# A change to a kernel

A Trainium2 kernel in Tile for eight cores. Each change is traced through the code before it is run; then its result is given, and at the end why.

## The inputs

From the reference program:

~~~python
D_MODEL = 1024
BATCH = 1
SEQ = 256
DEPTH = 2
CHUNK = 64
Q_BLOCK = 128
EPS = 1e-6
A_HEADS = 8
A_NOPE = 64
A_ROPE = 32
A_VDIM = 64
A_QLORA = 256
A_KVLORA = 128
ROPE_THETA = 10000.0
B_HEADS = 4
B_DIM = 64
POOL_WINDOWS = (2, 4, 8, 16)
POOL_CH = 64
A_WIDTH = A_HEADS * A_VDIM
B_WIDTH = B_HEADS * B_DIM
C_WIDTH = len(POOL_WINDOWS) * POOL_CH
D_MIX = A_WIDTH + B_WIDTH + C_WIDTH
A_IN = A_QLORA + A_KVLORA + A_ROPE
B_IN = 3 * B_WIDTH
D_IN = A_IN + B_IN + C_WIDTH
N_GROUPS = 4
EXPERTS_PER_GROUP = 8
TOP_K_INNER = 2
D_EXPERT = 256
kernel_name = 'hybrid_mla_stickbreak_pool_hmoe'
_drawn_inputs = setup_float32
def setup_float32(seed: int = 0) -> dict:
    key = jax.random.key(0)
    ks = jax.random.split(key, 20)
    L, D = DEPTH, D_MODEL
    def nrm(k, shape, fan_in):
        return jax.random.normal(k, shape, jnp.float32) * (fan_in ** -0.5)
    def gain(k, shape):
        return 1.0 + 0.02 * jax.random.normal(k, shape, jnp.float32)
    return {
        'x': jax.random.normal(ks[0], (BATCH, SEQ, D), jnp.float32),
        'norm1_g': gain(ks[1], (L, D)),
        'w_in': nrm(ks[2], (L, D, D_IN), D),
        'q_norm_g': gain(ks[3], (L, A_QLORA)),
        'w_uq': nrm(ks[4], (L, A_QLORA, A_HEADS * (A_NOPE + A_ROPE)), A_QLORA),
        'kv_norm_g': gain(ks[5], (L, A_KVLORA)),
        'w_ukv': nrm(ks[6], (L, A_KVLORA, A_HEADS * (A_NOPE + A_VDIM)), A_KVLORA),
        'pool_w': nrm(ks[7], (L, len(POOL_WINDOWS), POOL_CH, POOL_CH), POOL_CH),
        'pool_scale': gain(ks[8], (L, C_WIDTH)),
        'w_out': nrm(ks[9], (L, D_MIX, D), D_MIX),
        'norm2_g': gain(ks[10], (L, D)),
        'w_group': nrm(ks[11], (L, D, N_GROUPS), D),
        'b_group': 0.01 * jax.random.normal(ks[12], (L, N_GROUPS), jnp.float32),
        'w_expert': nrm(ks[13], (L, D, N_GROUPS * EXPERTS_PER_GROUP), D),
        'b_expert': 0.01 * jax.random.normal(ks[14], (L, N_GROUPS * EXPERTS_PER_GROUP), jnp.float32),
        'w_gate': nrm(ks[15], (L, N_GROUPS, EXPERTS_PER_GROUP, D, D_EXPERT), D),
        'w_up': nrm(ks[16], (L, N_GROUPS, EXPERTS_PER_GROUP, D, D_EXPERT), D),
        'w_down': nrm(ks[17], (L, N_GROUPS, EXPERTS_PER_GROUP, D_EXPERT, D), D_EXPERT),
        'final_g': gain(ks[18], (D,)),
    }
def setup_float32(seed=0):
    import zlib
    import numpy as np
    out = dict(_drawn_inputs(seed))
    spreads = {}
    factors = {'q_norm_g': 8.0, 'kv_norm_g': 2.823, 'b_group': 3.026, 'final_g': 8.481, 'b_expert': 3.218}
    for name, (base, spread) in spreads.items():
        noise = np.random.default_rng([zlib.crc32(name.encode()), seed]).standard_normal(out[name].shape)
        drawn = base * np.exp(spread * noise) if base else spread * noise
        out[name] = __import__('jax').numpy.asarray(drawn.astype(out[name].dtype))
    for name, factor in factors.items():
        out[name] = (out[name] * factor).astype(out[name].dtype)
    return out
def setup_inputs():
    return {k: jnp.asarray(v).astype(jnp.bfloat16) for k, v in setup_float32(0).items()}
~~~

## The kernel

This version passes the check below. Parts that the changes do not touch are left out, as marked.

~~~python
import numpy as np
import concourse.bass as bass
from concourse import mybir
BF = mybir.dt.bfloat16
F16 = mybir.dt.float16
F32 = mybir.dt.float32
U16 = mybir.dt.uint16
ALU = mybir.AluOpType
ACT = mybir.ActivationFunctionType
AX = mybir.AxisListType
ALLC = ("core_a", "core_b", "hbm")
G8 = [list(range(8))]
EPS = 1e-6
BIG = 60000.0
def input_shard_spec():
    return {
        "w_uq": (None, None, ALLC),
        "w_ukv": (None, None, ALLC),
        "w_out": (None, None, ALLC),
        "pool_scale": (None, ALLC),
# ... lines 21 to 28 left out
for _n, _w in (("ident", 128), ("nident", 128), ("ident_big", 128), ("mneg", 128), ("lneg", 128), ("neg8", 128),
               ("utri", 128), ("ones", 128), ("iota1", 32)):
# ... lines 31 to 33 left out
def _consts():
    p = np.arange(128)[:, None]
    c = np.arange(128)[None, :]
    a = np.zeros((128, C16_W), np.float16)
    def put(n, v):
        a[:, C16[n][0]:C16[n][1]] = v
    put("ident", p == c)
# ... lines 41 to 46 left out
    put("ones", 1.0)
    put("iota1", np.arange(1, 33)[None, :])
    es = ((np.arange(1024)[None, :] // 32) == np.arange(32)[:, None]).astype(np.float16)
    wm = np.zeros((4, 128, 384), np.float16)
    for g, w in enumerate((2, 4, 8, 16)):
        t = np.arange(256)
        full = ((t[None, :] - t[:, None] >= 0) & (t[None, :] - t[:, None] < w)) / np.minimum(t + 1.0, w)[None, :]
        full = full - np.eye(256)
        wm[g, :, 0:256] = full[0:128]
        wm[g, :, 256:384] = full[128:256, 128:256]
    pos = np.arange(256, dtype=np.float32)
    inv = 10000.0 ** (-np.arange(0, 32, 2, dtype=np.float32) / 32)
    ang = inv[:, None] * pos[None, :]
    cos, sin = np.cos(ang), np.sin(ang)
    cs64 = np.concatenate([cos, cos, -sin, sin], 0)
    cs = np.concatenate([cs64, cs64], 0).astype(np.float32)
    slot = np.zeros((128, 4), np.float32)
    slot[:, 0] = np.arange(128) % 32 + 1
    f32c = np.concatenate([cs, slot], 1).astype(np.float32)
    mk = np.zeros((2, 2, 256), np.float32)
    t = np.arange(256)
    mk[0, 0] = -BIG * (t < 64)
    mk[1, 0] = -BIG * ((t >= 128) & (t < 192))
    mk[0, 1] = BIG * ((t >= 64) & (t < 128))
    mk[1, 1] = BIG * (t >= 192)
    return a, es, wm, f32c, mk
def kernel(tc, ins, outs):
    nc = tc.nc
    a16, es_np, wm_np, f32_np, mk_np = _consts()
    c16_d = nc.inline_tensor(a16, name="c16")
    es_d = nc.inline_tensor(es_np, name="es")
# ... lines 78 to 84 stand in the diff
    with tc.sbuf_pool(name="cst", bufs=1) as cp, tc.sbuf_pool(name="wk", bufs=1) as wk, tc.sbuf_pool(name="wp", bufs=6) as wp, \
            tc.psum_pool(name="psa", bufs=5) as ppa, tc.psum_pool(name="psb", bufs=3) as ppb:
        def ps(shape=(128, 512), dt=F32):
            return ppa.tile(list(shape), dt, tag="psa", name="psa")
        def psB(shape=(128, 512), dt=F32):
            return ppb.tile(list(shape), dt, tag="psb", name="psb")
        nc.scalar.preload_act_table_set("natural_log_exp_and_others")
# ... lines 92 to 119 stand in the diff
            pw_ = psB()
            for i in range(n):
                nc.tensor.matmul(pw_[:, 0:cols], warm[:, 0:128], warm[:, 0:cols], start=True, stop=True)
        keep_warm(7)
        pid = nc.sync.partition_id()
# ... lines 125 to 131 stand in the diff
        wrf = [cp.tile([128, 36], F32, name=f"wrf{l}") for l in range(2)]
        pw = [cp.tile([64, 32], BF, name=f"pw{l}") for l in range(2)]
        bias = cp.tile([128, 2, 36], BF, name="bias")
# ... lines 135 to 141 stand in the diff
            if len(bulk) >= 4:
                tc.add_manual_dep(d.ins, bulk[-4], SYNC, reason="bulk pacing")
            bulk.append(d.ins.name)
        def load_attn(l):
            w = ins["w_in"][l].rearrange("(k p) c -> p k c", p=128)
            q = nc.sync.dma_start if l == 0 else bdma
            q(out=wA[l][:, :, 256:416], in_=w[:, :, 256:416]) if l == 0 else q(wA[l][:, :, 256:416], w[:, :, 256:416])
            if l == 0:
                nc.sync.dma_start(out=wA[l][:, :, 0:256], in_=w[:, :, 0:256])
            else:
                bdma(wA[l][:, 0:4, 0:256], w[:, 0:4, 0:256])
                bdma(wA[l][:, 4:8, 0:256], w[:, 4:8, 0:256])
            nc.gpsimd.tensor_copy(wA[l][:, :, 416:432], wA[l][:, :, 400:416])
            nc.gpsimd.tensor_copy(wA[l][:, :, 432:448], wA[l][:, :, 384:400])
            for a, b in ((wA[l][:, :, 448:512], w[:, :, bass.ds(hb * 64 + 416, 64)]),
                         (wA[l][:, :, 512:576], w[:, :, bass.ds(hb * 64 + 672, 64)]),
                         (wA[l][:, :, 576:608], w[:, :, bass.ds(pid * 32 + 928, 32)]),
                         (wA[l][:, :, 608:672], w[:, :, bass.ds(hb * 64 + 1184, 64)])):
                if l == 0:
                    nc.sync.dma_start(out=a, in_=b)
# ... lines 162 to 169 stand in the diff
            eng.dma_start(out=wo[l][0:64], in_=o[0:512].rearrange("(r p) d -> p r d", p=64))
            eng.dma_start(out=wo[l][64:96], in_=o[512:768].rearrange("(r p) d -> p r d", p=32))
            eng.dma_start(out=wo[l][96:128], in_=o[768:1024].rearrange("(r p) d -> p r d", p=32))
            eng.dma_start(out=wr[l][:, 0:32], in_=ins["w_expert"][l])
            eng.dma_start(out=wr[l][:, 32:36], in_=ins["w_group"][l])
        def load_moe(l):
            for e in range(4):
                wgu[l][e] = wp.tile([128, 8, 512], BF, tag="wgu", name=f"wgu{l}{e}")
                for hh in range(2):
                    ks = slice(hh * 4, hh * 4 + 4)
                    bdma(wgu[l][e][:, ks, 0:256], ins["w_gate"][l, 0, e].rearrange("(k p) f -> p k f", p=128)[:, ks])
                    bdma(wgu[l][e][:, ks, 256:512], ins["w_up"][l, 0, e].rearrange("(k p) f -> p k f", p=128)[:, ks])
# ... lines 182 to 204 stand in the diff
        load_small2(1, nc.sync)
# ... lines 206 to 212 stand in the diff
        nc.vector.tensor_copy(g1c[:], gp[:, 0:16])
        def act(o, i, f, **kw):
            return nc.scalar.activation(o, i, f, **kw)
        def rsq(o, i, key, scale=1.0, n=128):
            act(o, i, ACT.Ln, bias=epst[key][0:n, :], scale=scale)
# ... lines 218 to 227 stand in the diff
                for kk in range(2):
                    k = 2 * k2 + kk
                    nc.tensor.transpose(tp[:, kk * 256 + t * 128:kk * 256 + t * 128 + 128], xt[:, t, k * 128:(k + 1) * 128], idb[:])
            for kk in range(2):
                k = 2 * k2 + kk
# ... lines 233 to 254 stand in the diff
                nc.vector.tensor_copy(gsl[:, 0:1], g1c[:, bass.ds(pid_v + 8, 1)])
                nc.vector.tensor_copy(gsl[:, 1:2], gcol[:, bass.ds(pid_v + R_G2, 1)])
# ... lines 257 to 268 stand in the diff
            with tc.collective(replica_groups=G8, shared_outs=[dst], sems=1) as cc:
                (recv,) = cc.sems
# ... lines 271 to 291 stand in the diff
                i = 0
                for xx in parts:
                    for k in range(8):
                        nc.tensor.matmul(p[:, 0:256], wA[l][:, k, c0:c0 + 128], xx[:, k, :], start=(i == 0), stop=(i == n - 1))
# ... lines 296 to 371 stand in the diff
            sT = ps()
            nc.tensor.matmul(sT[:, 0:256], kTl[:, 0:128], qTl[:, 0:256], start=True, stop=False, skip_group_check=True)
            nc.tensor.matmul(sT[:, 256:384], kTl[:, 128:256], qTl[:, 128:256], start=False, stop=False, skip_group_check=True)
            ez = wk.tile([128, 384], F32, name="ez")
            lz = wk.tile([128, 384], F32, name="lz")
            sp = wk.tile([128, 384], F16, name="sp")
            az = wk.tile([128, 384], F16, name="az")
            act(ez[:], z[:, 0:384], ACT.Exp, scale=0.125)
# ... lines 380 to 399 stand in the diff
            dT = wk.tile([64, 256], F16, name="dT")
            nc.vector.tensor_copy(dT[:], pd[0:64, 0:256])
            mixed = wk.tile([128, 256], F16, name="mixed")
# ... lines 403 to 418 stand in the diff
                tpx = ps((128, 1024), BF)
                for t in range(2):
                    nc.tensor.transpose(tpx[:, t * 128:t * 128 + 128], xsl[:, t, :], idb[:])
                nc.vector.tensor_copy(xres[0][:], tpx[:, 0:256])
                nc.scalar.copy(xr16[0][:], tpx[:, 0:256])
            prep_late(l)
            pT2 = ps()
            for r in range(8):
# ... lines 427 to 439 stand in the diff
            pK = psB()
            for t in range(2):
                for r in range(8):
                    nc.tensor.matmul(pK[:, t * 128:t * 128 + 128], every[:, r, t * 128:t * 128 + 128], wo[l][:, r, :], start=(r == 0), stop=False)
                nc.tensor.matmul(pK[:, t * 128:t * 128 + 128], xr16[l][:, t * 128:t * 128 + 128], C("ident"), start=False, stop=True)
# ... lines 445 to 452 stand in the diff
            rsq(rt[:], ls[:, :, 36], "1024")
            lg = wk.tile([128, 2, 36], F32, name="lg")
            gm = wk.tile([128, 2], F32, name="gm")
            pen = wk.tile([128, 2, 4], F32, name="pen")
            elm = wk.tile([128, 2, 32], F32, name="elm")
            top = wk.tile([128, 2, 8], F32, name="top")
            for t in range(2):
                nc.vector.scalar_tensor_tensor(lg[:, t, :], ls[:, t, 0:36], rt[:, t:t + 1], bias[:, l, :], ALU.mult, ALU.add)
            nc.vector.tensor_reduce(gm[:], lg[:, :, 32:36], AX.X, ALU.max)
            for t in range(2):
                nc.vector.tensor_scalar(pen[:, t, :], lg[:, t, 32:36], gm[:, t:t + 1], -1e30, ALU.is_lt, ALU.mult)
            nc.vector.tensor_tensor(elm[:].rearrange("p t (g e) -> p t g e", g=4), lg[:, :, 0:32].rearrange("p t (g e) -> p t g e", g=4),
                                    pen[:].unsqueeze(3).broadcast_to([128, 2, 4, 8]), ALU.add)
            for t in range(2):
                nc.vector.max(top[:, t, :], elm[:, t, :])
            sel = wk.tile([128, 2, 32], F16, name="sel")
            nc.vector.tensor_tensor(sel[:], elm[:], top[:, :, 1:2].broadcast_to([128, 2, 32]), ALU.is_ge)
            pc = ps()
            nc.tensor.matmul(pc[:, 0:32], C("utri"), sel[:, 0, :], start=True, stop=True)
            nc.tensor.matmul(pc[:, 32:64], C("utri"), sel[:, 1, :], start=True, stop=False)
            nc.tensor.matmul(pc[:, 32:64], C("ones"), sel[:, 0, :], start=False, stop=True)
            pos = wk.tile([128, 2, 32], F16, name="pos")
            nc.vector.tensor_tensor(pos[:], pc[:, 0:64].rearrange("p (t e) -> p t e", t=2), sel[:], ALU.mult)
            P = wk.tile([128, 2, 4, 32], F16, name="P")
            for t in range(2):
                nc.vector.tensor_tensor(P[:, t], pos[:, t, bass.ds(pid_v * 4, 4)].unsqueeze(2).broadcast_to([128, 4, 32]),
                                        C("iota1").unsqueeze(1).broadcast_to([128, 4, 32]), ALU.is_equal)
# ... lines 480 to 486 left out
            for t in range(2):
                act(ge[:, t, :], lg[:, t, 32:36], ACT.Exp, bias=negm[:, t, 1:2], accum_out=gs[:, t:t + 1])
                act(ee[:, t, :], elm[:, t, :], ACT.Exp, bias=negm[:, t, 0:1])
                last_exp = act(e2[:, t:t + 1], top[:, t, 1:2], ACT.Exp, bias=negm[:, t, 0:1])
            tl = nc.scalar.preload_act_table_set("silu_and_others")
            if tl is not None:
                tc.add_manual_dep(tl.ins, last_exp.ins.name, NOSYNC, reason="table after the exps")
            ts = wk.tile([128, 8, 128], F16, name="ts")
            for h in range(2):
                pg = ps()
# ... lines 497 to 502 left out
                if h == 0:
                    nc.vector.tensor_tensor(ts[:, 0:4, :], pg[:].rearrange("p (r s) -> p r s", r=4),
                                            gs4.unsqueeze(2).broadcast_to([128, 4, 128]), ALU.mult)
                else:
                    for rr in range(4):
                        act(ts[:, 4 + rr, :], pg[:, rr * 128:rr * 128 + 128], ACT.Copy, scale=gs4[:, rr:rr + 1])
            wsum = wk.tile([128, 2], F32, name="wsum")
            nc.vector.scalar_tensor_tensor(wsum[:], e2[:], 1.0, gs[:], ALU.add, ALU.mult)
            nc.vector.reciprocal(wsum[:], wsum[:])
            cmb = wk.tile([128, 2, 32], F32, name="cmb")
            for t in range(2):
                nc.vector.scalar_tensor_tensor(cmb[:, t, :], ee[:, t, :], wsum[:, t:t + 1], sel[:, t, :], ALU.mult, ALU.mult)
            slr = wk.tile([128, 2, 6], BF, name="slr")
            for t in range(2):
                nc.vector.tensor_copy(slr[:, t, 2:6], cmb[:, t, bass.ds(pid_v * 4, 4)])
            nc.vector.tensor_copy(slr[:, :, 0], rt[:])
            nc.vector.tensor_tensor(slr[:, :, 1], rt[:], slr[:, :, 0], ALU.subtract)
            psl = psB()
            for t in range(2):
                nc.tensor.matmul(psl[:, 0:6], P[:, t].rearrange("p e s -> p (e s)"), slr[:, t, :], start=(t == 0), stop=(t == 1))
# ... lines 523 to 529 stand in the diff
            nc.vector.tensor_tensor(rslot[:, 0:1], rslot[:, 1:2], psl[:, 1:2], ALU.add)
            cslot = wk.tile([128, 1], F32, name="cslot")
            for e in range(4):
# ... lines 533 to 539 stand in the diff
            si = act(sil[:], pgu[:, 0:256], ACT.Silu, scale=rslot[:, 0:1])
            tl = nc.scalar.preload_act_table_set("natural_log_exp_and_others")
            if tl is not None:
                tc.add_manual_dep(tl.ins, si.ins.name, NOSYNC, reason="table after silu")
            hid = wk.tile([128, 256], F16, name="hid")
            nc.vector.scalar_tensor_tensor(hid[:], pgu[:, 256:512], cslot[:], sil[:], ALU.mult, ALU.mult)
            def scat(r2):
                pb = psB()
                for rr in range(2):
                    r = 2 * r2 + rr
                    nc.tensor.matmul(pb[:, rr * 256:rr * 256 + 256], es[:, r * 128:r * 128 + 128], posT[:], start=True, stop=True)
                nc.vector.tensor_scalar(PT[:, 2 * r2:2 * r2 + 2, :].rearrange("p r t -> p (r t)"), pb[:], cf[:, 256:257], None, ALU.is_equal)
            scat_mm = []
            ph = ps((128, 1024), F16)
            for f in range(2):
                nc.tensor.transpose(ph[:, f * 128:f * 128 + 128], hid[:, f * 128:f * 128 + 128], C("ident"))
            hT = wk.tile([128, 2, 128], F16, name="hT")
            nc.vector.tensor_copy(hT[:].rearrange("p f s -> p (f s)"), ph[:, 0:256])
            ysl = wk.tile([128, 8, 128], F16, name="ysl")
            for hh in range(2):
                py = ps()
# ... lines 561 to 563 left out
                                         start=(f == 0), stop=(f == 1), tile_position=(0, 32 * e))
                dst = ysl[:, hh * 4:hh * 4 + 4, :].rearrange("p r d -> p (r d)")
                if hh == 0:
                    nc.vector.tensor_copy(dst, py[:])
                else:
                    nc.scalar.copy(dst, py[:])
            gather(rec[:], ysl[:], "R p S f -> S p R f", how="rearrange")
            for r2 in range(4):
                scat(r2)
            pxx = ps()
            for r in range(8):
                nc.tensor.matmul(pxx[:, 0:256], rec[:, r, :], PT[:, r, :], start=(r == 0), stop=(r == 7))
# ... lines 576 to 582 stand in the diff
            if l == 0:
                nc.vector.tensor_scalar_mul(pay[:, 0:256].bitcast(F16), xm[:], gsl[:, 0:1])
            else:
                fx = wk.tile([128, 256], F16, name="fx")
                nc.vector.tensor_scalar_mul(fx[:], xm[:], gsl[:, 3:4])
                pf = ps((128, 1024), F16)
# ... lines 589 to 595 stand in the diff
            gather(nxt[:], pay[:], "R p f -> S p R f")
            if l == 0:
                nc.scalar.copy(xr16[1][:], xm[:])
            ssq = wk.tile([128, 2], F32, name="ssq")
            nc.vector.tensor_reduce(ssq[:], nxt[:, :, 256:260].bitcast(F32).rearrange("p r t -> p t r"), AX.X, ALU.add)
            hi = nxt[:, :, 0:256].bitcast(F16)
        rf = wk.tile([128, 2], F32, name="rf")
        rsq(rf[:], ssq[:], "1", scale=1.0 / 1024)
        ob = xt
        for t in range(2):
            src = nxt[:, :, t * 128:t * 128 + 128].bitcast(F16)
# ... lines 607 to 609 left out
            else:
                act(dst, src, ACT.Copy, scale=rf[:, t:t + 1])
            (nc.sync, nc.scalar)[t].dma_start(out=out[0, t * 128:t * 128 + 128, :], in_=ob[:, t, :])
~~~

## The check

Each version is built for the chip and then run in the instruction-level simulator with its race detector on. The run must end, and the outputs must be finite and agree with the reference within bounds. A version can fail by a data race, a semaphore race, a deadlock, NaN or inf, wrong values, a read of memory that it has not written, or a refusal by the build. The simulator fills memory that was never written with NaN and refuses most reads of bytes that still belong to an earlier tile. Tile gives a tile its slot at its first write; tiles of one tag take their slots in the order in which the code first writes them, while other ready work may be reordered; a deadlock over slots is found when the kernel is built. The race detector takes semaphore waits and drains, with what follows from them, as order. Queue order serves between TensorE's matmuls and transposes, except in the row-tile case below; on another engine it does not order a compute instruction's write after an earlier compute instruction's read, whatever the distance. It also counts as data races, when nothing orders them, two engines on one PSUM bank and 32-partition quadrant, reads included; two matmuls from different row tiles of one tiling mode into one bank and quadrant; and two Pool instructions in which different Q7 cores both read or both write the same 16 partitions, the cores being counted from each operand's start partition. A wait on an engine's compute instruction covers its earlier compute instructions. Most reads of SBUF or PSUM bytes last written under another tensor's name are refused, padding included.

## Change 1, to the kernel above

~~~diff
--- before.py
+++ after.py
@@ -78,7 +78,8 @@
     wm_d = nc.inline_tensor(wm_np, name="wmt")
     f32_d = nc.inline_tensor(f32_np, name="cf32")
     mk_d = nc.inline_tensor(mk_np, name="mkrows")
-    idh_d = nc.inline_tensor(np.eye(128, dtype=np.float16), name="idh")
+    import ml_dtypes
+    idb_d = nc.inline_tensor(np.eye(128).astype(ml_dtypes.bfloat16), name="idb")
     out = outs[0]
     SYNC = mybir.DependencyInfo(mybir.DependencyClass.Sync, mybir.DependencyReason.DATA)
     NOSYNC = mybir.DependencyInfo(mybir.DependencyClass.NoSync, mybir.DependencyReason.DATA)
@@ -92,28 +93,28 @@
         x = ins["x"]
         xt = cp.tile([128, 2, 1024], BF, name="xt")
         xsl = cp.tile([128, 2, 128], BF, name="xsl")
-        idh = cp.tile([128, 128], F16, name="idh")
         idb = cp.tile([128, 128], BF, name="idb")
         c16 = cp.tile([128, C16_W], F16, name="c16")
         es = cp.tile([32, 1024], F16, name="es")
         cf = cp.tile([128, 260], F32, name="cf")
         rows1 = cp.tile([16, 128], BF, name="rows1")
         rows2 = cp.tile([32, 128], BF, name="rows2")
+        rowsq = cp.tile([8, 128], BF, name="rowsq")
         for t in range(2):
             nc.sync.dma_start(out=xt[:, t, :], in_=x[0, t * 128:(t + 1) * 128, :])
-        nc.scalar.dma_start(out=idh[:], in_=idh_d[:, :])
+        nc.scalar.dma_start(out=idb[:], in_=idb_d[:, :])
         nc.scalar.dma_start(out=rows1[:], in_=ins["norm1_g"].rearrange("l (k p) -> (l k) p", p=128))
         warm = cp.tile([128, 512], BF, name="warm")
         nc.vector.memset(warm[:], 0.0)
         onesf = cp.tile([128, 128], F32, name="onesf")
-        e128 = cp.tile([128, 128], F32, name="e128")
-        e256 = cp.tile([128, 128], F32, name="e256")
+        ec = cp.tile([128, 2, 128], BF, name="ec")
         nc.vector.memset(onesf[:], 1.0)
-        nc.vector.memset(rows2[:], 0.0)
-        nc.gpsimd.memset(e128[:], 128 * EPS / 1024)
-        nc.gpsimd.memset(e256[:], 256 * EPS / 1024)
+        nc.gpsimd.memset(ec[:, 0], EPS * 8 / 1024)
+        nc.gpsimd.memset(ec[:, 1], EPS * 16 / 1024)
+        nc.gpsimd.memset(rowsq[:], 0.0)
+        nc.gpsimd.memset(rows2[:], 0.0)
         epst = {}
-        for key, v in (("1", EPS), ("128", 128 * EPS * EPS), ("256", 256 * EPS * EPS), ("1024", 1024 * EPS)):
+        for key, v in (("1", EPS), ("k", EPS * EPS), ("q", 96 * EPS * EPS), ("1024", 1024 * EPS)):
             epst[key] = cp.tile([128, 1], F32, name=f"eps{key}")
             nc.gpsimd.memset(epst[key][:], v)
         def keep_warm(n, cols=512):
@@ -125,7 +126,7 @@
         pid_v = nc.vector.partition_id()
         hb = nc.sync.snap(pid // 2)
         wA = [cp.tile([128, 8, 672], BF, name=f"wA{l}") for l in range(2)]
-        wuq = [cp.tile([128, 2, 96], BF, name=f"wuq{l}") for l in range(2)]
+        wuq = [cp.tile([128, 2, 128], BF, name=f"wuq{l}") for l in range(2)]
         wukv = [cp.tile([128, 128], BF, name=f"wukv{l}") for l in range(2)]
         wo = [cp.tile([128, 8, 128], BF, name=f"wo{l}") for l in range(2)]
         wr = [cp.tile([128, 36], BF, name=f"wr{l}") for l in range(2)]
@@ -135,7 +136,7 @@
         wgu = [[None] * 4 for l in range(2)]
         wd = [cp.tile([128, 4, 2, 1024], BF, name=f"wd{l}") for l in range(2)]
         wmt = cp.tile([128, 384], F16, name="wmt")
-        qk = cp.tile([98, 2, 256], F32, name="qk")
+        qk = [cp.tile([98, 2, 256], (F32, F16)[l], name=f"qk{l}") for l in range(2)]
         bulk = []
         def bdma(o, i):
             d = nc.sync.dma_start(out=o, in_=i)
@@ -162,8 +163,10 @@
                 else:
                     bdma(a, b)
         def load_small(l, eng):
-            eng.dma_start(out=wuq[l][:], in_=ins["w_uq"][l].rearrange("(k p) c -> p k c", p=128))
+            eng.dma_start(out=wuq[l][:, :, 0:96], in_=ins["w_uq"][l].rearrange("(k p) c -> p k c", p=128))
             eng.dma_start(out=wukv[l][:], in_=ins["w_ukv"][l])
+            nc.gpsimd.tensor_copy(wuq[l][:, :, 96:112], wuq[l][:, :, 80:96])
+            nc.gpsimd.tensor_copy(wuq[l][:, :, 112:128], wuq[l][:, :, 64:80])
         def load_small2(l, eng):
             nc.sync.dma_start(out=pw[l][:], in_=ins["pool_w"][l, bass.ds(hb, 1), :, bass.ds((pid % 2) * 32, 32)].rearrange("a c d -> (a c) d"))
             o = ins["w_out"][l]
@@ -182,23 +185,24 @@
             for e in range(4):
                 for f in range(2):
                     bdma(wd[l][:, e, f], ins["w_down"][l, 0, e, f * 128:f * 128 + 128, :])
+        R_G2, R_GQ, R_GK, R_FIN, R_PS = 0, 16, 20, 22, 30
+        nc.scalar.dma_start(out=rowsq[0:4, :], in_=ins["q_norm_g"].rearrange("l (k p) -> (l k) p", p=128))
+        nc.scalar.dma_start(out=rowsq[4:6, :], in_=ins["kv_norm_g"].rearrange("l (k p) -> (l k) p", p=128))
         load_attn(0)
-        nc.gpsimd.dma_start(out=rows2[0:16, :], in_=ins["norm2_g"].rearrange("l (k p) -> (l k) p", p=128))
-        nc.gpsimd.dma_start(out=rows2[16:20, :], in_=ins["q_norm_g"].rearrange("l (k p) -> (l k) p", p=128))
-        nc.gpsimd.dma_start(out=rows2[20:22, :], in_=ins["kv_norm_g"].rearrange("l (k p) -> (l k) p", p=128))
-        nc.gpsimd.dma_start(out=rows2[22:30, :], in_=ins["final_g"].rearrange("(k p) -> k p", p=128))
-        nc.gpsimd.dma_start(out=rows2[30:32, 0:32], in_=ins["pool_scale"][:, :])
-        R_G2, R_GQ, R_GK, R_FIN, R_PS = 0, 16, 20, 22, 30
-        load_small(0, nc.scalar)
-        nc.scalar.dma_start(out=c16[:], in_=c16_d[:, :])
-        nc.scalar.dma_start(out=cf[:], in_=f32_d[:, :])
-        nc.scalar.dma_start(out=qk[96:98], in_=mk_d[:, :, :])
+        nc.sync.dma_start(out=cf[:], in_=f32_d[:, :])
+        load_small(0, nc.sync)
+        nc.sync.dma_start(out=c16[:], in_=c16_d[:, :])
+        nc.sync.dma_start(out=qk[0][96:98], in_=mk_d[:, :, :])
+        nc.sync.dma_start(out=wmt[:], in_=wm_d[bass.ds(hb, 1)].rearrange("a p c -> (a p) c"))
+        nc.sync.dma_start(out=rows2[0:16, :], in_=ins["norm2_g"].rearrange("l (k p) -> (l k) p", p=128))
+        nc.sync.dma_start(out=rows2[22:30, :], in_=ins["final_g"].rearrange("(k p) -> k p", p=128))
+        nc.sync.dma_start(out=rows2[30:32, 0:32], in_=ins["pool_scale"][:, :])
+        load_small2(0, nc.sync)
         nc.sync.dma_start(out=xsl[:], in_=x[0, :, bass.ds(nc.sync.snap(pid * 128), 128)].rearrange("(t p) d -> p t d", p=128))
-        nc.sync.dma_start(out=wmt[:], in_=wm_d[bass.ds(hb, 1)].rearrange("a p c -> (a p) c"))
-        load_small2(0, nc.sync)
-        nc.gpsimd.dma_start(out=bias[:, :, 0:32], in_=ins["b_expert"][:, :].unsqueeze(0).broadcast_to([128, 2, 32]))
-        nc.gpsimd.dma_start(out=bias[:, :, 32:36], in_=ins["b_group"][:, :].unsqueeze(0).broadcast_to([128, 2, 4]))
-        nc.gpsimd.dma_start(out=es[:], in_=es_d[:, :])
+        nc.sync.dma_start(out=bias[:, :, 0:32], in_=ins["b_expert"][:, :].unsqueeze(0).broadcast_to([128, 2, 32]))
+        nc.sync.dma_start(out=bias[:, :, 32:36], in_=ins["b_group"][:, :].unsqueeze(0).broadcast_to([128, 2, 4]))
+        nc.sync.dma_start(out=es[:], in_=es_d[:, :])
+        nc.gpsimd.dma_start(out=qk[1][96:98], in_=mk_d[:, :, :])
         load_moe(0)
         load_attn(1)
         load_small(1, nc.sync)
@@ -206,7 +210,6 @@
         load_moe(1)
         def C(n, rows=128):
             return c16[0:rows, C16[n][0]:C16[n][1]]
-        nc.vector.tensor_copy(idb[:], idh[:])
         gp = ps((128, 1024), BF)
         nc.tensor.transpose(gp[:, 0:16], rows1[:], idb[0:16, 0:16])
         g1c = cp.tile([128, 16], F32, name="g1c")
@@ -218,10 +221,16 @@
             return act(o, o, ACT.Exp, scale=-0.5)
         xg = cp.tile([128, 8, 256], F16, name="xg0")
         x_all = cp.tile([128, 8, 2, 128], F16, name="x_all")
+        nxt = cp.tile([128, 8, 260], U16, name="nxt")
+        nxt_f = wk.tile([128, 1024], F32, name="nxt_f")[:]
         PT = cp.tile([128, 8, 256], F16, name="PT")
         xl = x_all[:].rearrange("p r t d -> p r (t d)")
         ssq = wk.tile([128, 2], F32, name="ssq")
         junk = PT[:, 0:4, :].rearrange("p r t -> p (r t)")
+        act(junk, xt[:, 0, :], ACT.Square, accum_out=ssq[:, 0:1])
+        junk2 = nxt_f
+        nc.gpsimd.tensor_tensor(junk2, xt[:, 1, :], xt[:, 1, :], ALU.mult)
+        nc.vector.tensor_reduce(ssq[:, 1:2], junk2, AX.X, ALU.add)
         for k2 in range(4):
             tp = ps((128, 1024), BF)
             for t in range(2):
@@ -233,22 +242,14 @@
                 src = tp[:, kk * 256:kk * 256 + 256]
                 act(xg[:, k, :], src, ACT.Copy, scale=g1c[:, k:k + 1])
                 nc.vector.scalar_tensor_tensor(xl[:, k, :], src, g1c[:, k:k + 1], xg[:, k, :], ALU.mult, ALU.subtract)
-        for t in range(2):
-            nc.vector.scalar_tensor_tensor(junk, xt[:, t, :], 1.0, xt[:, t, :], ALU.mult, ALU.mult, accum_out=ssq[:, t:t + 1])
-        gp2 = psB((128, 1024), BF)
-        nc.tensor.transpose(gp2[:, 0:32], rows2[:], idb[0:32, 0:32])
         gcol = cp.tile([128, 32], F32, name="gcol")
-        nc.vector.tensor_copy(gcol[:], gp2[:, 0:32])
+        gcq = cp.tile([128, 8], F32, name="gcq")
         g2x = cp.tile([128, 16], F32, name="g2x")
-        wuqf = [cp.tile([128, 2, 128], F32, name=f"wuqf{l}") for l in range(2)]
-        wukvf = [cp.tile([128, 128], F32, name=f"wukvf{l}") for l in range(2)]
         gsl = cp.tile([128, 4], F32, name="gsl")
-        def prep_small(l):
-            for c in range(2):
-                g = gcol[:, R_GQ + 2 * l + c:R_GQ + 2 * l + c + 1]
-                for a, b, s in ((0, 96, 0), (96, 112, 80), (112, 128, 64)):
-                    nc.vector.tensor_scalar(wuqf[l][:, c, a:b], wuq[l][:, c, s:s + b - a], g, 16.0 * 96 ** -0.5, ALU.mult, ALU.mult)
-            nc.vector.tensor_scalar(wukvf[l][:], wukv[l][:], gcol[:, R_GK + l:R_GK + l + 1], 128 ** 0.5, ALU.mult, ALU.mult)
+        def prep_gains():
+            gp2 = psB((128, 1024), BF)
+            nc.tensor.transpose(gp2[:, 0:32], rows2[:], idb[0:32, 0:32])
+            nc.vector.tensor_copy(gcol[:], gp2[:, 0:32])
         def prep_late(l):
             if l == 0:
                 nc.vector.tensor_scalar_mul(g2x[:], gcol[:, R_G2:R_G2 + 16], 32.0)
@@ -257,12 +258,14 @@
                 nc.vector.tensor_copy(gsl[:, 2:3], gcol[:, bass.ds(pid_v + (R_G2 + 8), 1)])
                 nc.vector.tensor_copy(gsl[:, 3:4], gcol[:, bass.ds(pid_v + R_FIN, 1)])
             nc.vector.tensor_scalar(wrf[l][:], wr[l][:], gsl[:, 1 + l:2 + l], 32.0, ALU.mult, ALU.mult)
+        gq_p = psB((128, 1024), BF)
+        nc.tensor.transpose(gq_p[:, 0:8], rowsq[:], idb[0:8, 0:8])
+        nc.vector.tensor_copy(gcq[:], gq_p[:, 0:8])
         xres = [cp.tile([128, 256], F32, name=f"xres{i}") for i in range(2)]
         xr16 = [cp.tile([128, 256], F16, name="xr16")] * 2
         every = cp.tile([128, 8, 256], F16, name="every")
         lg_all = cp.tile([128, 8, 74], F32, name="lg_all")
         rec = cp.tile([128, 8, 128], F16, name="rec")
-        nxt = cp.tile([128, 8, 260], U16, name="nxt")
         va = cp.tile([128, 2, 128], F16, name="va")
         nc.gpsimd.memset(va[:], 1.0)
         def gather(dst, src, pat, how="repeat"):
@@ -271,21 +274,27 @@
                 inc = cc.remote_dma_broadcast_einops(dst, src, remote_sem=recv, **{how: pat})
                 cc.wait_inc(recv, inc, acquire=[dst])
         ones1 = onesf[:, 0:1]
+        onesbb = cp.tile([128, 128], BF, name="onesbb")
+        onesb = onesbb[:, 0:1]
+        nc.gpsimd.memset(onesbb[:], 1.0)
         hi, lo = xg, xl
         xcur = xres[0]
         for l in range(2):
             dg = wk.tile([128, 2, 128], F32, name="dg")
+            dge = wk.tile([128, 2, 128], BF, name="dge")
+            dgef = dge[:].rearrange("p t c -> p (t c)")
+            rbc = wk.tile([128, 256], F32, name="rbc")
+            rt_tok = wk.tile([128, 2], F32, name="rt_tok")
+            csr = wk.tile([64, 256], F32, name="csr")
             def norms():
                 for t in range(2):
-                    nc.vector.tensor_scalar_mul(dg[:, t, :], idh[:], ssq[:, t:t + 1])
+                    nc.vector.tensor_scalar_mul(dg[:, t, :], idb[:], ssq[:, t:t + 1])
+                nc.gpsimd.tensor_copy(dge[:], dg[:])
                 pr_ = psB()
                 nc.tensor.matmul(pr_[:, 0:256], onesf[:], dg[:].rearrange("p t c -> p (t c)"), start=True, stop=True)
                 rsq(rbc[:], pr_[:, 0:256], "1", scale=1.0 / 1024)
+                nc.gpsimd.tensor_tensor(csr[:], cf[0:64, 0:256], rbc[0:64, :], ALU.mult)
                 rsq(rt_tok[:], ssq[:], "1", scale=1.0 / 1024)
-                nc.gpsimd.tensor_tensor(csr[:], cf[0:64, 0:256], rbc[0:64, :], ALU.mult)
-            rbc = wk.tile([128, 256], F32, name="rbc")
-            rt_tok = wk.tile([128, 2], F32, name="rt_tok")
-            csr = wk.tile([64, 256], F32, name="csr")
             def proj(c0, parts, p=None):
                 p = ps() if p is None else p
                 n = 8 * len(parts)
@@ -296,76 +305,67 @@
                         i += 1
                 return p
             both = (hi, lo) if l == 0 else (hi,)
-            dgf = dg[:].rearrange("p t c -> p (t c)")
-            cq = wk.tile([128, 2, 256], F32, name="cq")
-            ckv = wk.tile([128, 256], F32, name="ckv")
-            sq = wk.tile([128, 3, 256], F32, name="sq")
+            qkl = qk[l]
+            ch = wk.tile([128, 3, 256], F16, name="ch")
+            cl = wk.tile([128, 3, 256], F16, name="cl")
+            sq = wk.tile([128, 3, 256], F16, name="sq")
+            def latent(p, c):
+                g = gcq[:, 4 + l:5 + l] if c == 2 else gcq[:, 2 * l + c:2 * l + c + 1]
+                nc.vector.tensor_scalar_mul(ch[:, c, :], p[:, 0:256], g)
+                act(sq[:, c, :], p[:, 0:256], ACT.Square, scale=0.25)
+                if l == 0:
+                    nc.vector.scalar_tensor_tensor(cl[:, c, :], p[:, 0:256], g, ch[:, c, :], ALU.mult, ALU.subtract)
+            cparts = (ch, cl) if l == 0 else (ch,)
             p = proj(256, both)
             if l == 1:
                 norms()
-            nc.vector.tensor_copy(ckv[:], p[:, 0:256])
-            act(sq[:, 2, :], p[:, 0:256], ACT.Square)
-            p4 = proj(384, both)
+            latent(p, 2)
+            p = proj(0, both)
+            latent(p, 0)
             if l == 0:
                 norms()
-                prep_small(0)
+            p = proj(128, both)
+            latent(p, 1)
+            np_ = len(cparts)
+            pkb = ps()
+            nc.tensor.matmul(pkb[0:64, 0:256], C("ones")[:, 0:64], sq[:, 2, :], start=True, stop=False)
+            nc.tensor.matmul(pkb[0:64, 0:256], ec[:, 0, 0:64], dgef, start=False, stop=True)
+            pk = psB()
+            for i, cc_ in enumerate(cparts):
+                nc.tensor.matmul(pk[0:64, 0:256], wukv[l][:, 0:64], cc_[:, 2, :], start=(i == 0), stop=(i == np_ - 1))
+            rkb = wk.tile([64, 256], F32, name="rkb")
+            rsq(rkb[:], pkb[0:64, 0:256], "k", scale=0.125, n=64)
+            nc.vector.tensor_tensor(qkl[0:64, 1, :], pk[0:64, 0:256], rkb[:], ALU.mult)
+            p4 = proj(384, both)
             bqk = wk.tile([128, 2, 256], F16, name="bqk")
             tmpk = wk.tile([64, 256], F32, name="tmpk")
             nc.vector.tensor_tensor(bqk[64:128, 0, :], p4[64:128, 0:256], rbc[64:128, :], ALU.mult)
             nc.vector.tensor_tensor(tmpk[:], p4[0:64, 0:256], csr[:], ALU.mult)
-            nc.vector.tensor_tensor(qk[64:96, 1, :], tmpk[0:32, :], tmpk[32:64, :], ALU.add)
-            pkb = ps()
-            nc.tensor.matmul(pkb[:, 0:256], onesf[:], sq[:, 2, :], start=True, stop=False)
-            nc.tensor.matmul(pkb[:, 0:256], e128[:], dgf, start=False, stop=True)
+            nc.vector.tensor_tensor(qkl[64:96, 1, :], tmpk[0:32, :], tmpk[32:64, :], ALU.add)
+            pqb = ps()
             for c in range(2):
-                p = proj(c * 128, both)
-                nc.vector.tensor_copy(cq[:, c, :], p[:, 0:256])
-                act(sq[:, c, :], p[:, 0:256], ACT.Square)
-            rkb = wk.tile([64, 256], F32, name="rkb")
-            rsq(rkb[:], pkb[0:64, 0:256], "128", n=64)
-            pk = ps()
-            nc.tensor.matmul(pk[0:64, 0:256], wukvf[l][:, 0:64], ckv[:], start=True, stop=True)
-            pv = psB()
-            for t in range(2):
-                nc.tensor.matmul(pv[:, 128 + t:129 + t], sq[:, 2, t * 128:t * 128 + 128], ones1, start=True, stop=False)
-                nc.tensor.matmul(pv[:, 128 + t:129 + t], dg[:, t, :], e128[:, 0:1], start=False, stop=True)
-                nc.tensor.matmul(pv[:, t * 64:t * 64 + 64], ckv[:, t * 128:t * 128 + 128], wukvf[l][:, 64:128], start=True, stop=True)
-            nc.vector.tensor_tensor(qk[0:64, 1, :], pk[0:64, 0:256], rkb[:], ALU.mult)
-            rk = wk.tile([128, 2], F32, name="rk")
-            rsq(rk[:], pv[:, 128:130], "128")
+                nc.tensor.matmul(pqb[:, 0:256], C("ones"), sq[:, c, :], start=(c == 0), stop=False)
+            nc.tensor.matmul(pqb[:, 0:256], ec[:, 1, :], dgef, start=False, stop=True)
             pq = ps()
             for c in range(2):
-                nc.tensor.matmul(pq[:, 0:256], wuqf[l][:, c, :], cq[:, c, :], start=(c == 0), stop=(c == 1))
-            pqb = ps()
-            for c in range(2):
-                nc.tensor.matmul(pqb[:, 0:256], onesf[:], sq[:, c, :], start=(c == 0), stop=False)
-            nc.tensor.matmul(pqb[:, 0:256], e256[:], dgf, start=False, stop=True)
+                for i, cc_ in enumerate(cparts):
+                    nc.tensor.matmul(pq[:, 0:256], wuq[l][:, c, :], cc_[:, c, :], start=(c == 0 and i == 0), stop=(c == 1 and i == np_ - 1))
             rqb = wk.tile([128, 256], F32, name="rqb")
-            rsq(rqb[:], pqb[:, 0:256], "256")
-            for t in range(2):
-                act(va[:, t, 0:64], pv[:, t * 64:t * 64 + 64], ACT.Copy, scale=rk[:, t:t + 1])
+            rsq(rqb[:], pqb[:, 0:256], "q", scale=6.0)
             tmpq = wk.tile([128, 256], F32, name="tmpq")
             csq = wk.tile([128, 256], F32, name="csq")
-            nc.gpsimd.tensor_tensor(csq[64:128, :], cf[64:128, 0:256], rqb[64:128, :], ALU.mult)
-            nc.vector.tensor_tensor(qk[0:64, 0, :], pq[0:64, 0:256], rqb[0:64, :], ALU.mult)
-            nc.vector.tensor_tensor(tmpq[64:128, :], pq[64:128, 0:256], csq[64:128, :], ALU.mult)
-            nc.vector.tensor_tensor(qk[64:96, 0, :], tmpq[64:96, :], tmpq[96:128, :], ALU.add)
+            nc.vector.tensor_tensor(csq[64:128, :], cf[64:128, 0:256], pq[64:128, 0:256], ALU.mult)
+            nc.vector.tensor_tensor(qkl[0:64, 0, :], pq[0:64, 0:256], rqb[0:64, :], ALU.mult)
+            nc.vector.tensor_tensor(tmpq[64:128, :], csq[64:128, :], rqb[64:128, :], ALU.mult)
+            nc.vector.tensor_tensor(qkl[64:96, 0, :], tmpq[64:96, :], tmpq[96:128, :], ALU.add)
             p5 = proj(512, (hi,), psB())
             nc.vector.tensor_tensor(bqk[64:128, 1, :], p5[0:64, 0:256], rbc[0:64, :], ALU.mult)
-            vu = wk.tile([128, 2, 96], F16, name="vu")
-            pvu = psB()
-            for t in range(2):
-                for k in range(8):
-                    nc.tensor.matmul(pvu[:, t * 96:t * 96 + 96], hi[:, k, t * 128:t * 128 + 128], wA[l][:, k, 576:672],
-                                     start=(k == 0), stop=(k == 7))
-            for t in range(2):
-                act(vu[:, t, :], pvu[:, t * 96:t * 96 + 96], ACT.Copy, scale=rt_tok[:, t:t + 1])
             z = psB()
             nc.tensor.matmul(z[:, 0:256], bqk[64:128, 1, 0:128], bqk[64:128, 0, 0:256], start=True, stop=False, skip_group_check=True)
             nc.tensor.matmul(z[:, 256:384], bqk[64:128, 1, 128:256], bqk[64:128, 0, 128:256], start=False, stop=False, skip_group_check=True)
             nc.tensor.matmul(z[:, 0:128], C("ident_big"), C("mneg"), start=False, stop=False, skip_group_check=True)
             nc.tensor.matmul(z[:, 256:384], C("ident_big"), C("mneg"), start=False, stop=True, skip_group_check=True)
-            qTl, kTl = qk[:, 0, :], qk[:, 1, :]
+            qTl, kTl = qkl[:, 0, :], qkl[:, 1, :]
             sc = ps()
             nc.tensor.matmul(sc[:, 0:128], qTl[:, 0:128], kTl[:, 0:128], start=True, stop=True)
             nc.tensor.matmul(sc[:, 128:384], qTl[:, 128:256], kTl[:, 0:256], start=True, stop=True)
@@ -380,20 +380,39 @@
             nc.vector.tensor_scalar_min(ez[:], ez[:], float(2.0 ** 60))
             act(lz[:], ez[:], ACT.Ln, bias=1.0)
             mx = wk.tile([128, 2], F32, name="mx")
-            dgm = wk.tile([128, 2, 128], F32, name="dgm")
+            dgm = wk.tile([128, 2, 128], BF, name="dgm")
             for t in range(2):
                 a, b = ((0, 128), (128, 384))[t]
                 nc.vector.tensor_reduce(mx[:, t:t + 1], sc[:, a:b], AX.X, ALU.max)
                 nc.vector.tensor_scalar_mul(dgm[:, t, :], C("nident"), mx[:, t:t + 1])
             dgmf = dgm[:].rearrange("p t c -> p (t c)")
-            nc.tensor.matmul(sT[:, 0:256], onesf[:], dgmf, start=False, stop=False, skip_group_check=True)
-            nc.tensor.matmul(sT[:, 256:384], onesf[:], dgmf[:, 128:256], start=False, stop=True, skip_group_check=True)
+            pv = ps()
+            for t in range(2):
+                nc.tensor.matmul(pv[:, 128 + t:129 + t], sq[:, 2, t * 128:t * 128 + 128], C("ones")[:, 0:1], start=True, stop=False)
+                nc.tensor.matmul(pv[:, 128 + t:129 + t], dge[:, t, :], ec[:, 0, 0:1], start=False, stop=True)
+                for i, cc_ in enumerate(cparts):
+                    nc.tensor.matmul(pv[:, t * 64:t * 64 + 64], cc_[:, 2, t * 128:t * 128 + 128], wukv[l][:, 64:128], start=(i == 0), stop=(i == np_ - 1))
+            rk = wk.tile([128, 2], F32, name="rk")
+            rsq(rk[:], pv[:, 128:130], "k", scale=0.125)
+            vu = wk.tile([128, 2, 96], F16, name="vu")
+            pvu = psB()
+            for t in range(2):
+                for k in range(8):
+                    nc.tensor.matmul(pvu[:, t * 96:t * 96 + 96], hi[:, k, t * 128:t * 128 + 128], wA[l][:, k, 576:672],
+                                     start=(k == 0), stop=(k == 7))
+            for t in range(2):
+                nc.vector.tensor_scalar_mul(va[:, t, 0:64], pv[:, t * 64:t * 64 + 64], rk[:, t:t + 1])
+            nc.tensor.matmul(sT[:, 0:256], onesbb[:], dgmf, start=False, stop=False, skip_group_check=True)
+            nc.tensor.matmul(sT[:, 256:384], onesbb[:], dgmf[:, 128:256], start=False, stop=True, skip_group_check=True)
             pT = wk.tile([128, 384], F16, name="pT")
             act(pT[:], sT[:, 0:384], ACT.Exp)
+            for t in range(2):
+                act(vu[:, t, :], pvu[:, t * 96:t * 96 + 96], ACT.Copy, scale=rt_tok[:, t:t + 1])
             nc.vector.scalar_tensor_tensor(sp[:], z[:, 0:384], 0.125, lz[:], ALU.mult, ALU.max)
             nc.tensor.matmul(z[:, 0:256], C("lneg"), sp[:, 0:256], start=False, stop=False, skip_group_check=True)
             nc.tensor.matmul(z[:, 256:384], C("lneg"), sp[:, 256:384], start=False, stop=False, skip_group_check=True)
             nc.tensor.matmul(z[:, 128:256], C("neg8"), sp[:, 256:384], start=False, stop=True, skip_group_check=True)
+            act(az[:], z[:, 0:384], ACT.Exp, scale=0.125)
             pd = psB()
             nc.tensor.matmul(pd[0:64, 0:256], vu[:, 0, 32:96], wmt[:, 0:256], start=True, stop=False)
             nc.tensor.matmul(pd[0:64, 128:256], vu[:, 1, 32:96], wmt[:, 256:384], start=False, stop=True)
@@ -403,16 +422,18 @@
             pya = ps()
             nc.tensor.matmul(pya[:, 0:256], va[:, 0, :], pT[:, 0:256], start=True, stop=False)
             nc.tensor.matmul(pya[:, 128:256], va[:, 1, :], pT[:, 256:384], start=False, stop=True)
-            act(az[:], z[:, 0:384], ACT.Exp, scale=0.125)
+            if l == 0:
+                prep_gains()
             pyc = psB()
             nc.tensor.matmul(pyc[0:32, 0:256], pw[l][:], dT[:], start=True, stop=True)
-            rden = wk.tile([64, 256], F32, name="rden")
-            nc.vector.reciprocal(rden[:], pya[64:128, 0:256])
-            nc.vector.tensor_tensor(mixed[0:64, :], pya[0:64, 0:256], rden[:], ALU.mult)
-            nc.vector.tensor_scalar_mul(mixed[96:128, :], pyc[0:32, 0:256], gcol[0:32, R_PS + l:R_PS + l + 1])
             pyb = psB()
             nc.tensor.matmul(pyb[0:32, 0:256], vu[:, 0, 0:32], az[:, 0:256], start=True, stop=False)
             nc.tensor.matmul(pyb[0:32, 128:256], vu[:, 1, 0:32], az[:, 256:384], start=False, stop=True)
+            den = wk.tile([64, 256], F32, name="den")
+            act(den[:], pya[64:128, 0:256], ACT.Ln)
+            act(den[:], den[:], ACT.Exp, scale=-1.0)
+            nc.vector.tensor_tensor(mixed[0:64, :], pya[0:64, 0:256], den[:], ALU.mult)
+            nc.vector.tensor_scalar_mul(mixed[96:128, :], pyc[0:32, 0:256], gcol[0:32, R_PS + l:R_PS + l + 1])
             nc.vector.tensor_copy(mixed[64:96, :], pyb[0:32, 0:256])
             gather(every[:], mixed[:], "R p f -> S p R f")
             if l == 0:
@@ -427,13 +448,13 @@
                 nc.tensor.matmul(pT2[:, 0:256], wo[l][:, r, :], every[:, r, :], start=(r == 0), stop=(r == 7))
             xn = xres[1]
             nc.vector.tensor_tensor(xn[:], pT2[:, 0:256], xcur[:], ALU.add)
-            sqx = wk.tile([128, 256], F32, name="sqx")
+            sqx = wk.tile([128, 256], BF, name="sqx")
             act(sqx[:], xn[:], ACT.Square)
             plg = ps()
             for t in range(2):
                 nc.tensor.matmul(plg[:, t * 37:t * 37 + 36], xn[:, t * 128:t * 128 + 128], wrf[l][:], start=True, stop=True)
             for t in range(2):
-                nc.tensor.matmul(plg[:, t * 37 + 36:t * 37 + 37], sqx[:, t * 128:t * 128 + 128], ones1, start=True, stop=True)
+                nc.tensor.matmul(plg[:, t * 37 + 36:t * 37 + 37], sqx[:, t * 128:t * 128 + 128], onesb, start=True, stop=True)
             lgs = wk.tile([128, 74], F32, name="lgs")
             nc.vector.tensor_copy(lgs[:], plg[:, 0:74])
             gather(lg_all[:], lgs[:], "R p f -> S p R f")
@@ -445,8 +466,6 @@
             xk = wk.tile([128, 2, 128], F16, name="xk")
             nc.scalar.copy(xk[:].rearrange("p t d -> p (t d)"), pK[:, 0:256])
             gather(x_all[:].rearrange("p r t d -> p r (t d)"), xk[:].rearrange("p t d -> p (t d)"), "R p f -> S p R f")
-            if l == 0:
-                prep_small(1)
             ls = wk.tile([128, 2, 37], F32, name="ls")
             nc.vector.tensor_reduce(ls[:].rearrange("p t c -> p (t c)"), lg_all[:].rearrange("p r c -> p c r"), AX.X, ALU.add)
             rt = wk.tile([128, 2], F32, name="rt")
@@ -523,7 +542,7 @@
             pgu = ps()
             for k in range(8):
                 for e in range(4):
-                    nc.tensor.matmul(pgu[32 * e:32 * e + 32, :], ts[:, k, 32 * e:32 * e + 32], wgu[l][e][:, k, :], start=(k == 0), stop=(k == 7),
+                    last_gu = nc.tensor.matmul(pgu[32 * e:32 * e + 32, :], ts[:, k, 32 * e:32 * e + 32], wgu[l][e][:, k, :], start=(k == 0), stop=(k == 7),
                                      tile_position=(0, 32 * e))
             rslot = wk.tile([128, 2], F32, name="rslot")
             nc.vector.tensor_copy(rslot[:, 1:2], psl[:, 0:1])
@@ -533,7 +552,8 @@
                 nc.vector.tensor_tensor(cslot[32 * e:32 * e + 32, :], rslot[32 * e:32 * e + 32, 0:1], psl[32 * e:32 * e + 32, 2 + e:3 + e], ALU.mult)
             pp2 = psB((128, 1024), F16)
             for t in range(2):
-                nc.tensor.transpose(pp2[0:32, t * 128:t * 128 + 128], pos[:, t, :], C("ident"))
+                tt = nc.tensor.transpose(pp2[0:32, t * 128:t * 128 + 128], pos[:, t, :], C("ident"))
+                tc.add_manual_dep(tt.ins, last_gu.ins.name, NOSYNC, reason="after the experts' first product")
             posT = wk.tile([32, 256], F16, name="posT")
             nc.vector.tensor_copy(posT[:], pp2[0:32, 0:256])
             sil = wk.tile([128, 256], F32, name="sil")
@@ -576,7 +596,7 @@
             xm = xres[0]
             nc.vector.tensor_tensor(xm[:], pxx[:, 0:256], xn[:], ALU.add)
             xcur = xm
-            sqy = wk.tile([128, 256], F32, name="sqy")
+            sqy = wk.tile([128, 256], BF, name="sqy")
             act(sqy[:], xm[:], ACT.Square)
             pay = wk.tile([128, 260], U16, name="pay")
             pq2 = ps()
@@ -589,7 +609,7 @@
                 for t in range(2):
                     nc.tensor.transpose(pf[:, t * 128:t * 128 + 128], fx[:, t * 128:t * 128 + 128], C("ident"))
             for t in range(2):
-                nc.tensor.matmul(pq2[:, t:t + 1], sqy[:, t * 128:t * 128 + 128], ones1, start=True, stop=True)
+                nc.tensor.matmul(pq2[:, t:t + 1], sqy[:, t * 128:t * 128 + 128], onesb, start=True, stop=True)
             if l == 1:
                 nc.vector.tensor_copy(pay[:, 0:256].bitcast(F16), pf[:, 0:256])
             nc.vector.tensor_copy(pay[:, 256:260].bitcast(F32), pq2[:, 0:2])
~~~

### Trace

**1. Hunks.**
- Constants: `idh` becomes a BF16 `idb` loaded directly. New `rowsq`, `ec` (BF), and `epst` keys `k`, `q`.
- `wuq` widens from 96 to 128 columns. `qk` becomes two tiles, F32 and F16.
- `load_small` gains two Pool copies. Many DMAs move to the sync queue.
- The first `ssq` is split over ACT, Pool and Vector with scratch `nxt_f`. `prep_small` and the F32 weights go; `gcq` and `prep_gains` come.
- Attention: `latent` yields `ch`, `cl`, `sq` in F16. `dge`, `onesbb` and a BF `dgm` are new. `pv`, `pvu` and `az` move. `den` replaces `rden`.
- MoE: squares in BF, and a manual dependency from the `pos` transposes to `last_gu`.

**2. Names removed.** Does any printed line still use `idh`, `e128`, `wuqf`, `cq`, `ckv`, `prep_small` or the keys `"128"`, `"256"`? Both `prep_small` calls are deleted, `norms` now reads `idb`, and the `rsq` calls use `"k"`, `"q"`, `"1"`, `"1024"`. `rbc`, `rt_tok` and `csr` are created ahead of `def norms()`. Nothing dangling is printed.

**3. `rows2` and `rowsq` bytes.** `rows2` is cleared whole, then rows 0:16, 22:30 and 30:32 (32 columns) are loaded, so rows 16:22 stay zero rather than unwritten. `rowsq` is cleared, then 0:4 and 4:6 are loaded; rows 6:8 are zero. The transposes read 32 and 8 whole rows, all written. The DMAs overlap the memsets, and Tile orders such overlaps within one tile.

**4. `gcol` before its writer?** `prep_gains` runs for `l == 0` after `pya`. The first printed readers are `mixed[96:128]`, after it, and `prep_late(0)`, later still. The latents read `gcq`, copied before the loop: columns 2l+c for q (0..3) and 4+l for kv (4, 5). These match the row order of the loads.

**5. `ssq`.** `act(junk, xt[:, 0, :], ..., accum_out=ssq[:, 0:1])` writes 1024 F16 elements in `PT[:, 0:4]`, which is 4×256. Pool writes 1024 F32 in `nxt_f`, and Vector reduces it to `[128,1]`. The scratch has its own name and tag, so it does not share bytes with the remotely written `nxt`.

**6. Norm arithmetic.** For k, `sq` is p²/16 and `ec[:, 0]` is 8·EPS/1024. Times 0.125 this gives Σp²/128 + EPS·ss/1024, and the bias adds EPS². That equals mean p² + EPS(ss/1024+EPS), the nested norm with the first factor cancelled. For q, scale 6 gives 96·Σp²/256 + 96·EPS·ss/1024, with 96·EPS² added, so the 96^-0.5 is included. BF rounding affects only the epsilon terms.

**7. Query rope.** `wuq` 96:112 copies 80:96 and 112:128 copies 64:80, as the removed `(96,112,80),(112,128,64)` did. `csq` now multiplies `cf` by `pq`, then `rqb` comes in `tmpq`: the same product in another order. One input is PSUM and one SBUF, within the Trainium skill's PSUM page, which allows a Vector instruction at most one PSUM tensor. Pool no longer touches this path, so it has no PSUM operand.

**8. `qk[1]` in F16.** The mask source is F32 and the destination F16, so the DMA casts. The Trainium skill's DMA page ties casting to GpSimd, and the line is `nc.gpsimd.dma_start(out=qk[1][96:98], ...)`. `qk[0]` is F32 to F32 on sync. 60000 is 1875·32, exact in F16 and below its maximum. Rows 0:64 and 64:96 are written in each layer, so the 98-row matmul reads nothing unwritten.

**9. Operand types.** `wukv` (BF) against `ch` (F16) is the pairing of `wA` against `xg`. `ones` F16 meets `sq` F16; `ec` BF meets `dge` BF; `onesbb` BF meets `dgm` BF; `sqx` and `sqy` BF meet `onesb` BF. F32 operands meet only F32: `onesf` with `dg`, layer 0's q with k, `xn` with `wrf`. Accumulation stays in F32 PSUM.

**10. `pv` groups in one bank.** For each t, column 128+t opens and closes with two matmuls, then `t*64` opens and closes with two (layer 0) or one. Could a later `start=True` destroy an earlier result? It clears bits, not data, and no earlier group adds again. The open `sT` group is in another bank.

**11. PSUM slots.** Tag `psb` has 3: `pk`, `p5`, `z`, `pvu`, `pd`, then `gp2` (layer 0), `pyc`, `pyb`. At `pd` the live ones are `z` and `pvu`; `p5` was freed by the `bqk` copy. `gp2` needs `z` or `pvu`: the `vu` activations precede, and `az`, now ahead of `pd`, needs only the `lneg`/`neg8` matmuls already issued. `gp2` waits for `rows2` and is freed by the `gcol` copy. Tag `psa` has 5: around `pv`, only `sc` and `sT` are held, with `pq` and `pqb` drained by Vector and ACT. No cycle.

**12. Queues.** Pool's `wuq[1]` copies wait for `load_small(1)`, which stands before `load_moe(1)` in the sync order. Layer 0 takes 4 of 6 `wgu` slots, so that wait needs no compute that Pool itself must feed. The `last_gu` edge points from a later to an earlier TensorE instruction, and `pp2` is not needed by `last_gu`.

**13. Pool and bank races.** New Pool operands (`dge`, `nxt_f`, `csr`, the memsets) all start at partition 0, and the shifted `csq` left Pool. ACT and Vector both read `p` in `latent`; Tile serialises same-bank pairs.

**14. Values.** The BF `dgm` rounds the maximum, but the same rounded number is subtracted for every key of a query and divides out by `den`. With scores near 80 the error is about 0.25, so `pT` stays small in F16 and the sum stays well above zero for `Ln`. Layer 0 keeps hi plus lo latents and F32 scores, so its routing sees little change. Layer 1 drops to F16 latents and scores, an error of a few hundredths on large logits; one close expert choice could flip. `hi` alone already fed that layer. BF squares average over 1024 channels, giving about 1e-4.

**15. Space.** Added: `nxt_f` 4096, `ch`/`cl` 3072, `qk` 1024 and about 1.7 KB of small tiles, near 9.9 KB. Removed: `wuqf`/`wukvf` 3072, `cq`/`ckv` 3072, `e*` 1024, and halves of `sq`, `dgm`, `sqx`, `sqy`, near 10 KB. Little net change. `cl` is created in layer 1 without being written, and no line reads it there.

**16. Weighing.** No fault is certain. The riskiest new access is the F16 `qk[1]` with its mask rows, closed by the casting DMA on `nc.gpsimd` and by 60000 fitting F16. The residual risk is layer 1 precision. The forecast is that the version passes.

Verdict before the run: it passes the check (chance of passing: 80 in 100).

### Result

The version passed the check.

## Why change 1 passed

A near version was refused by the build:

~~~text
AssertionError: tensor_tensor: in0 and in1 cannot both be in PSUM; an instruction reads at most one non-scalar input from PSUM (copy one to SBUF first)
~~~

From that version to this one:

~~~diff
--- before.py
+++ after.py
@@ -430,5 +430,8 @@
             nc.tensor.matmul(pyb[0:32, 0:256], vu[:, 0, 0:32], az[:, 0:256], start=True, stop=False)
             nc.tensor.matmul(pyb[0:32, 128:256], vu[:, 1, 0:32], az[:, 256:384], start=False, stop=True)
-            nc.vector.tensor_tensor(mixed[0:64, :], pya[0:64, 0:256], pya[64:128, 0:256], ALU.divide)
+            den = wk.tile([64, 256], F32, name="den")
+            act(den[:], pya[64:128, 0:256], ACT.Ln)
+            act(den[:], den[:], ACT.Exp, scale=-1.0)
+            nc.vector.tensor_tensor(mixed[0:64, :], pya[0:64, 0:256], den[:], ALU.mult)
             nc.vector.tensor_scalar_mul(mixed[96:128, :], pyc[0:32, 0:256], gcol[0:32, R_PS + l:R_PS + l + 1])
             nc.vector.tensor_copy(mixed[64:96, :], pyb[0:32, 0:256])
~~~

The near version broke at the softmax division. `pya` is one PSUM tile: rows 0:64 hold the weighted values, and rows 64:128 hold the denominators, made by the columns of `va` left at 1.0.

The near version divided these directly, with `pya[0:64, 0:256]` and `pya[64:128, 0:256]` both as tensor inputs of one Vector instruction. Its message names the rule: `in0 and in1 cannot both be in PSUM`. Only the lines around `den` differ, so the pair is certain.

Here `act(den[:], pya[64:128, 0:256], ACT.Ln)` takes the denominator from PSUM into the SBUF tile `den`. `act(den[:], den[:], ACT.Exp, scale=-1.0)` turns it into its reciprocal, and the multiply then has one PSUM input and one SBUF input. In the kernel before the change, `rden`, written by `nc.vector.reciprocal`, did the same job.

The Trainium skill's PSUM page states the same limit and adds that trn2 reads the second PSUM input as zeros and reports no error. The build is stricter than the chip here; the near version on a chip was not run.

`Ln` is safe because the denominator is a sum of exponentials taken after subtracting nearly the row maximum. `Ln` and `Exp` share the preloaded set `natural_log_exp_and_others`.

The trace in hindsight. The forecast was right. Step 14 decided the values at `den` ("the sum stays well above zero for `Ln`"), and step 7 stated the one-PSUM-input rule, but only for `csq`. No step applied that rule to the multiply of `pya` by `den`, and step 16 put the greatest risk in `qk[1]` instead.

Step 15's "about 1.7 KB of small tiles" is a little low: `ec` 512, `onesbb` 256, `dge` 512, `rowsq` 256, `gcq` 32 and the wider `wuq` 256 make 1824 bytes. Its list of removals also leaves out `idh`, 256 bytes. The net is still a small decrease.

Step 13 counts `csr` among the new Pool operands, but Pool wrote `csr` before the change too; the new `wuq` copies, which also start at partition 0, are missing from its list. Step 11's finding of no cycle stands.

The result settles step 14's doubt about layer 1 precision for this check's inputs. Step 14's size of the scores, "near 80", was a guess.

To carry over. When a change alters how a matmul result is normalised inside one PSUM tile, check each Vector instruction for two tensor inputs in PSUM, even when they are different partitions of the same tile. Copying or transforming one of them into SBUF first satisfies the rule.
